# A change to a kernel

A Trainium2 kernel in Tile. Each change is traced through the code before it is run; then its result is given, and at the end why.

## The inputs

From the reference program:

~~~python
D_MODEL = 2048
BATCH = 1
SEQ = 512
DEPTH = 1
ATTN_HEADS = 8
ATTN_HEAD_DIM = 128
ATTN_WIDTH = ATTN_HEADS * ATTN_HEAD_DIM
Q_BLOCK = 128
SSM_WIDTH = D_MODEL // 4
SSM_GROUP = 16
SSM_GROUPS = SSM_WIDTH // SSM_GROUP
SSM_STATE = 64
DT_MIN = 1e-3
DT_MAX = 1e-1
N_BRANCHES = 2
PEER_HEADS = 8
PEER_N_KEYS = 128
PEER_N_EXPERTS = PEER_N_KEYS * PEER_N_KEYS
PEER_QUERY_DIM = 256
PEER_HALF_DIM = PEER_QUERY_DIM // 2
PEER_TOPK = 16
PEER_CHUNK = 128
N_MOD = 6
RMS_EPS = 1e-6
NEG_INF = -1e30
IN_SIZES = (ATTN_WIDTH, ATTN_WIDTH, ATTN_WIDTH, ATTN_HEADS, SSM_WIDTH, D_MODEL, D_MODEL)
IN_WIDTH = sum(IN_SIZES)
IN_SPLIT_POINTS = tuple(int(v) for v in np.cumsum(IN_SIZES)[:-1])
kernel_name = "hybrid_s5_fox_peer_block"
~~~

The reference program's inputs, by name, type and shape:

~~~text
x: float32 [1, 512, 2048]
c: float32 [1, 2048]
w_ada: float32 [1, 2048, 12288]
b_ada: float32 [1, 12288]
norm1_w: float32 [1, 2048]
w_in: float32 [1, 2048, 7688]
b_forget: float32 [1, 8]
q_norm_w: float32 [1, 128]
k_norm_w: float32 [1, 128]
ssm_A_re: float32 [1, 32, 64]
ssm_A_im: float32 [1, 32, 64]
ssm_log_dt: float32 [1, 32]
ssm_B_re: float32 [1, 32, 64, 16]
ssm_B_im: float32 [1, 32, 64, 16]
ssm_C_re: float32 [1, 32, 16, 64]
ssm_C_im: float32 [1, 32, 16, 64]
ssm_D: float32 [1, 32, 16]
w_glu: float32 [1, 512, 512]
b_glu: float32 [1, 512]
w_ssm_up: float32 [1, 512, 2048]
w_attn_up: float32 [1, 1024, 2048]
w_out: float32 [1, 2048, 2048]
norm2_w: float32 [1, 2048]
w_peer_q: float32 [1, 2048, 2048]
peer_sub_keys: float32 [1, 8, 2, 128, 128]
peer_u: float32 [1, 16384, 2048]
peer_v: float32 [1, 16384, 2048]
~~~

## The kernel

This version passes the check below. Parts that the changes do not touch are left out, as marked.

~~~python
from contextlib import ExitStack
import concourse.bass as bass
import concourse.tile as tile
from concourse import mybir
from concourse.masks import make_identity
F32 = mybir.dt.float32
F32R = mybir.dt.float32r
I32 = mybir.dt.int32
U32 = mybir.dt.uint32
BF = mybir.dt.bfloat16
AF = mybir.ActivationFunctionType
ALU = mybir.AluOpType
PSUM = bass.MemoryType.PSUM
DRAM = bass.MemoryType.DRAM
P = 128
S = 512
D = 2048
KT = D // P
NH = 8
TT = S // P
EPS = 1e-6
NEG = -1e30
TM = S - P
NX = 32
TS = P + NX
TD = S - TS
REP = P // NX if NX else 0
NSX = NX
XS = 0.8
XV = 0.4
PV = 5
GH = 7
VB = 3
LN = 3
VF = 3
LG = 8
WP = 7
XP = 5
TODO = ('', 't', 't', 'g', 't', 'g', 't', 'g')
PE_ROWS = (2, 3, 5, 6, 7, 12)
NA = 3
XT = 5
WT = (0, 1)
NT = 4
W3 = 0
WV = ()
ST = 1
S0 = 75
RS = (0, 1, 3, 4, 5, 6, 7)
SH = (0,) * 8 + (2,) * 8
TW = -(-TD // 32) * 32
CH = [(c, min(P, TD - c)) for c in range(0, TD, P)]
PI = 3.14159265358979
TWO_PI_HI = 6.28125
TWO_PI_MID = 0.0019350051879882812
TWO_PI_LO = 3.0199159819567e-07
MAGIC = 12582912.0
class Builder:
    def __init__(self, ctx, tc, a, out, dbg=None, stop=None):
        self.ctx, self.tc, self.nc, self.a, self.out = ctx, tc, tc.nc, a, out
        self.dbg = dbg or {}
        self.stop = stop
        self.uid = 0
        self.early = []
        self.bg = []
    def pool(self, es, name, bufs=1, space=None, side=None, **kw):
        k = dict(name=name, bufs=bufs, **kw)
        if space is not None:
            k["space"] = space
        if side is not None:
            k["side"] = side
        return es.enter_context(self.tc.tile_pool(**k))
    def t(self, pool, shape, dt=F32, tag=None, bufs=None):
        self.uid += 1
        k = {}
        if bufs is not None:
            k["bufs"] = bufs
        return pool.tile(list(shape), dt, tag=tag, name=f"{tag}_{self.uid}", **k)
    def dump(self, name, ap):
        if name in self.dbg:
            dst, f = self.dbg[name]
            self.nc.sync.dma_start(f(dst), ap)
    def mm3(self, ps, lhi, llo, rhi, rlo, start, stop):
        mm = self.nc.tensor.matmul
        mm(ps, lhi, rhi, start=start, stop=False)
        mm(ps, lhi, rlo, start=False, stop=False)
        mm(ps, llo, rhi, start=False, stop=stop)
    def split(self, hi, lo, src, lo_eng=None):
        nc = self.nc
        nc.scalar.copy(hi, src)
        return (lo_eng or nc.vector).tensor_sub(lo, src, hi.bitcast(F32))
    def wload(self, w2d, k0, nk, c0, cols, perm=None):
        nc = self.nc
        wf = self.t(self.wpool, [P, nk, cols], F32, "wf")
        if perm == "cols":
            n = cols // 4
            for k in range(nk):
                nc.sync.dma_start(wf[:, k].rearrange("p (g c) -> p g c", g=4),
                                  w2d[(k0 + k) * P:(k0 + k + 1) * P].rearrange("p (g c) -> p g c", g=4)
                                  [:, :, c0:c0 + n])
        else:
            nc.sync.dma_start(wf, w2d[k0 * P:(k0 + nk) * P, c0:c0 + cols].rearrange("(k p) c -> p k c", p=P))
        return wf
    def wunit(self, w2d, k0, nk, c0, cols, perm=None):
        with self.tc.high_priority(4000):
            wf = self.early.pop(0) if self.early else self.wload(w2d, k0, nk, c0, cols, perm)
            hi = self.t(self.wpool, [P, nk, cols], F32R, "whi", bufs=2)
            lo = self.t(self.wpool, [P, nk, cols], F32R, "wlo", bufs=2)
            if perm == "cols":
                for k in range(nk):
                    a, b = (w[:, k].rearrange("p (n g c) -> p n g c", g=4, c=32) for w in (hi, lo))
                    self.split(a, b, wf[:, k].rearrange("p (g n c) -> p n g c", g=4, c=32))
            else:
                self.split(hi, lo, wf)
        return hi, lo
    def background(self, *gens):
        self.bg.extend(gens)
    def tick(self):
        for b in self.bg:
            b[2] += b[1]
            while b[2] >= 1 and b[0]:
                b[2] -= 1
                try:
                    next(b[0][0])
                except StopIteration:
                    b[0].pop(0)
                    b[2] += 1
    def flush(self, b):
        while b[0]:
            for _ in b[0].pop(0):
                pass
    def proj(self, w2d, nk, c0, cols, act, pool, tag):
        nn = cols // P
        ps = [self.t(pool, [P, S], F32, tag) for _ in range(nn)]
        for k0 in range(0, nk, 4):
            hi, lo = self.wunit(w2d, k0, 4, c0, cols)
            for n in range(nn):
                for k in range(4):
                    ah, al = act(k0 + k)
                    c = slice(n * P, (n + 1) * P)
                    self.mm3(ps[n], hi[:, k, c], lo[:, k, c], ah, al, k0 + k == 0, k0 + k == nk - 1)
            self.tick()
        return ps
    def proj_tok(self, w2d, nk, c0, act, pool, tag):
        mm = self.nc.tensor.matmul
        ps = [self.t(pool, [P, 2, 256], F32, tag) for _ in range(2)]
        for k0 in range(0, nk, 4):
            hi, lo = self.wunit(w2d, k0, 4, c0, 256)
            for t in range(TT):
                o = ps[t // 2][:, t % 2, :]
                for k in range(4):
# ... lines 152 to 155 left out
                    mm(o, al, hi[:, k, :], start=False, stop=kk == nk - 1, skip_group_check=True)
            self.tick()
        return ps
    def exp_small(self, pool, x, shape, tag):
        V = self.nc.vector
# ... lines 161 to 165 left out
        V.tensor_scalar(n, x, 1.4426950408889634, None, op0=ALU.mult)
        yield
        V.tensor_scalar(n, n, MAGIC, None, op0=ALU.add)
        yield
        V.tensor_scalar(n, n, MAGIC, None, op0=ALU.subtract)
# ... lines 171 to 182 left out
        V.tensor_scalar(n, n, 127.0, None, op0=ALU.add)
# ... lines 184 to 186 left out
        V.tensor_scalar(e, e, 23, None, op0=ALU.arith_shift_left)
# ... lines 188 to 190 left out
    def rsqrt(self, r, v, tmp):
        nc = self.nc
        nc.scalar.activation(r, v, AF.Sqrt)
        nc.vector.reciprocal(r, r)
        nc.vector.tensor_mul(tmp, r, r)
        nc.vector.tensor_mul(tmp, tmp, v)
        nc.vector.tensor_scalar(tmp, tmp, -0.5, 1.5, op0=ALU.mult, op1=ALU.add)
        nc.vector.tensor_mul(r, r, tmp)
# ... lines 199 to 236 left out
    def ada(self, m, q, pool, bufs=None, tag="adaw"):
# ... lines 238 to 253 left out
    def mcol(self, m, k):
        return self.modc[:, m * KT + k:m * KT + k + 1]
    def pcol(self, m, k):
        return self.modp[:, (m - 2) * KT + k:(m - 2) * KT + k + 1]
    def permute(self, pool, m0, n):
# ... lines 259 to 262 left out
        rows = self.t(pool, [r, P], F32, "pmr", bufs=1)
        nc.scalar.copy(rows, tp[0:r])
        nc.sync.dma_start(self.md[m0 - 2:m0 - 2 + n].rearrange("m (k c) -> (m k) c", c=P), rows)
        back = self.t(pool, [r, 4, 32], F32, "pmb", bufs=1)
# ... lines 267 to 272 left out
    def start(self, es, w_u, then):
        nc, V, G = self.nc, self.nc.vector, self.nc.gpsimd
# ... lines 275 to 281 left out
        for q in range(4):
            for n in range(KT):
# ... lines 284 to 286 left out
                if q and n in WT:
                    seq.append(("w", q - 1, WT.index(n)))
        at = len(seq) - W3
        seq[at:at] = [("w", 3, c) for c in range(2)]
        tiles = {}
        free = [(ap, "adaw", NA)] * NA + [(self.wpool, "wf", None)] * 3
        def load():
            while seq and (free or seq[0][0] == "x"):
                key = seq.pop(0)
                if key[0] == "x":
                    t = self.t(xp, [P, D], F32, "xt", bufs=TT)
# ... lines 298 to 313 left out
        def take(*key):
            t, slot = tiles.pop(key)
            free.append(slot)
            return t
# ... lines 318 to 393 left out
        def share(q, ws):
            for n in range(4):
                hi, lo = ws[n // 2]
                cc = slice(n % 2 * P, (n % 2 + 1) * P)
                for k in range(4):
                    kk = 4 * q + k
                    ah, al = self.h[kk]
                    self.mm3(ups[n], hi[:, k, cc], lo[:, k, cc], ah, al, kk == 0, kk == KT - 1)
                    yield
        first = self.s5_loads()
        load()
        s5 = self.s5_setup(first)
        for _ in range(S0):
# ... lines 407 to 444 left out
        for _ in pend:
            pass
        for _ in s5:
# ... lines 448 to 470 left out
    def s5_setup(self, loads):
        nc, a, cp = self.nc, self.a, self.cpool
        J = 16
# ... lines 474 to 488 left out
        def nt(tag):
            return self.t(self.s5w, [P, J], F32, tag)
# ... lines 491 to 634 left out
    def s5_tile(self, m, jj, bt, u):
# ... lines 636 to 643 left out
        def v(x):
            return x.rearrange("p (c t) -> p c t", c=4)
        V = nc.vector
# ... lines 647 to 674 left out
        def v(x):
            return x.rearrange("p (c t) -> p c t", c=4)
# ... lines 677 to 747 left out
    def v_tok(self, pss):
        out = []
        for b in range(2):
            v = self.t(self.apool, [P, 2, 256], F32, "a")
            self.nc.scalar.copy(v, pss[b])
            out.append(v)
        return out
# ... lines 755 to 764 left out
        def score(t):
            n = (t + 1) * P
            q0 = slice(t * P, n)
            sm = self.t(ap, [P, 2], F32, "sm", bufs=4)
            ps = self.t(self.ptp, [P, S], F32, "tp")
            nc.tensor.matmul(ps[:, 0:n], q[:, q0], k[:, 0:n], start=True, stop=True)
            s = ss[t] = self.t(ap, [P, S], F32, "S", bufs=3)
            nc.vector.scalar_tensor_tensor(s[:, 0:n], ps[:, 0:n], self.cq[:, t, h:h + 1], ncum[:, 0:n],
                                           op0=ALU.add, op1=ALU.add)
            nc.vector.tensor_add(s[:, q0], s[:, q0], self.mask)
            nc.vector.tensor_reduce(sm[:, 0:1], s[:, 0:n], op=ALU.max, axis=mybir.AxisListType.X, negate=True)
            nc.scalar.activation(s[:, 0:n], s[:, 0:n], AF.Exp, bias=sm[:, 0:1], accum_out=sm[:, 1:2])
            nc.vector.reciprocal(sm[:, 1:2], sm[:, 1:2])
            nc.scalar.activation(s[:, 0:n], s[:, 0:n], AF.Copy, scale=sm[:, 1:2])
        def trans(t):
            n = (t + 1) * P
            s = ss.pop(t)
            pt = self.t(self.ptp, [P, S], F32, "tp")
            for j in range(t + 1):
                nc.tensor.transpose(pt[:, j * P:(j + 1) * P], s[:, j * P:(j + 1) * P], self.ident)
            pT = pts[t] = self.t(ap, [P, S], F32, "PT", bufs=2)
            nc.scalar.copy(pT[:, 0:n], pt[:, 0:n])
        def value(t):
            pT = pts.pop(t)
            po = self.t(self.ptp, [P, P], F32, "tp")
            c = slice((h % 2) * P, (h % 2) * P + P)
            for j in range(t + 1):
                nc.tensor.matmul(po, v[j // 2][:, j % 2, c], pT[:, j * P:(j + 1) * P], start=j == 0, stop=j == t)
            nc.scalar.copy(y[:, t * P:(t + 1) * P], po)
# ... lines 794 to 805 left out
        gs = []
# ... lines 807 to 824 left out
    def gates(self, jp, pool, tag):
        nc, w = self.nc, self.a["w_in"][0]
        r = []
        for base in (3592, 5640):
            ps = self.proj(w, KT, base + jp * 256, 256, lambda k: self.h[k], self.pmm, "mm")
            for i in range(2):
                sg = self.t(pool, [P, S], F32, tag)
                nc.scalar.activation(sg, ps[i], AF.Sigmoid)
                r.append(sg)
        return r
    def merge(self, jp, sg, ys, ya):
        nc = self.nc
        pu = self.proj(self.a["w_ssm_up"][0], 4, jp * 256, 256, lambda k: ys[k], self.pmx, "mx")
        for i in range(2):
            nc.vector.tensor_mul(sg[i], sg[i], pu[i])
        pa = self.proj(self.a["w_attn_up"][0], 8, jp * 256, 256, lambda k: ya[k], self.pmx, "mx")
        for i in range(2):
            nc.vector.tensor_mul(sg[2 + i], sg[2 + i], pa[i])
            m = self.t(self.apool, [P, S], F32, "a")
            nc.gpsimd.tensor_add(m, sg[i], sg[2 + i])
            self.dump(f"mg{jp * 2 + i}", m)
            self.mg.append(m)
    def wout(self, es):
# ... lines 848 to 858 left out
        def load(q):
            xl = self.t(rp, [P, 16, P], F32, "xl", bufs=2)
            for g in (0, 2, 1, 3):
                nc.sync.dma_start(xl[g * 32:(g + 1) * 32], x2t[g, :, :, q * P:(q + 1) * P])
            xls.append(xl)
        load(0)
        for q in range(4):
# ... lines 866 to 875 left out
            for i in range(4):
# ... lines 877 to 881 left out
                if n == 0:
                    nc.scalar.activation(self.sacc, x2, AF.Square)
                elif n == KT - 1:
                    self.slast = self.t(self.n2p, [P, S], F32, "dg")
                    nc.scalar.activation(self.slast, x2, AF.Square)
# ... lines 887 to 895 left out
    def rows(self, row, src, n, e):
# ... lines 897 to 902 left out
        for gi, m in ((0, P), (1, NX)):
            if m:
                nc.scalar.copy(row[0:m, gi, :, k4 * 32:k4 * 32 + 32], tp[0:m, gi].rearrange("p (g c) -> p g c", g=4))
        if k4 == 3:
            for gi, m in ((0, P), (1, NX)):
# ... lines 908 to 910 left out
    def norm2(self, hss):
        nc, rp = self.nc, self.n2p
        ps = self.t(self.ptp, [P, TT], F32, "tp")
        for t in range(TT):
            for i, sq in enumerate((self.sacc, self.slast)):
                nc.tensor.matmul(ps[:, t:t + 1], sq[:, t * P:(t + 1) * P], self.ones[:, 0:1], start=i == 0, stop=i == 1)
        ms, rs, tm = (self.t(rp, [P, TT], F32, f"n2{x}") for x in range(3))
        nc.vector.tensor_scalar(ms, ps, 1.0 / D, EPS, op0=ALU.mult, op1=ALU.add)
        self.rsqrt(rs, ms, tm)
        dg = self.t(rp, [P, S], F32, "dg").rearrange("p (t c) -> p t c", t=TT)
        for t in range(TT):
            nc.vector.tensor_scalar(dg[:, t], self.ident, rs[:, t:t + 1], None, op0=ALU.mult)
        rb = self.t(self.pA, [P, S], F32, "A", bufs=2)
        for t in range(TT):
            nc.tensor.matmul(rb[:, t * P:(t + 1) * P], self.ones, dg[:, t], start=True, stop=True)
        a2 = self.t(rp, [P, KT], F32, "a2")
        nc.vector.scalar_tensor_tensor(a2, self.modp[:, 2 * KT:3 * KT], 1.0, self.col1[:, 112:128],
                                       op0=ALU.add, op1=ALU.mult)
        self.h2 = []
        self.h2s = []
        yield
        hfs = []
        def scaled(k):
            if k < KT:
                hf = self.t(rp, [P, S], F32, "hf", bufs=3)
                nc.vector.scalar_tensor_tensor(hf, self.x2[k], a2[:, k:k + 1], rb, op0=ALU.mult, op1=ALU.mult)
                hfs.append(hf)
        scaled(0)
        for k in range(KT):
            scaled(k + 1)
            hf, sh = hfs.pop(0), self.pcol(3, k)
            for pool, c, dst in ((self.h2p, slice(P, S), self.h2), (self.h2sp, slice(0, P), self.h2s)):
                n = c.stop - c.start
                hi, lo = self.t(pool, [P, n], F32R, "hi", bufs=KT), self.t(pool, [P, n], F32R, "lo", bufs=KT)
                nc.scalar.activation(hi, hf[:, c], AF.Identity, bias=sh)
                nc.vector.scalar_tensor_tensor(lo, hf[:, c], sh, hi.bitcast(F32), op0=ALU.add, op1=ALU.subtract)
                dst.append((hi, lo))
            hs = self.t(rp, [P, TS], F32, "hs", bufs=4)
            nc.gpsimd.tensor_scalar(hs, hf[:, 0:TS], 1.0, sh, op0=ALU.mult, op1=ALU.add)
            hss.append(hs)
            yield
    def norm2_rows(self, hss):
        for k in range(KT):
            if k % 4 == 0:
                row = self.t(self.n2p, [P, 2, 4, P], F32, "row", bufs=1)
            self.rows(row, hss.pop(0), k, 0)
            yield
    def top16(self, l, pool, n):
        V = self.nc.vector
        for v, i, src in l:
            V.max(out=v[:, 0:8], in_=src)
        for v, i, src in l:
            V.max_index(i[:, 0:8], v[:, 0:8], src)
        ws = [self.t(pool, [P, n], F32, "tk", bufs=2) for _ in l]
        for w, (v, i, src) in zip(ws, l):
            V.match_replace(out=w, in_to_replace=v[:, 0:8], in_values=src, imm_value=-3.0e38)
        for w, (v, i, src) in zip(ws, l):
            V.max(out=v[:, 8:16], in_=w)
        for w, (v, i, src) in zip(ws, l):
            V.max_index(i[:, 8:16], v[:, 8:16], w)
    def routes(self, es, norm, rows, opened, early):
        nc, V, G = self.nc, self.nc.vector, self.nc.gpsimd
        pq = self.pool(es, "pq", 1, PSUM)
        w2 = self.a["w_peer_q"][0]
        mm = nc.tensor.matmul
        wfs, ws, todo = {}, {}, []
        NU = NH * 4
        def load(u):
            if u < NU:
                wfs[u] = self.t(self.wpool, [P, 4, 256], F32, "wf")
                for g in (0, 2, 1, 3):
                    r0, c0 = g * S + u % 4 * P, u // 4 * 256
                    nc.sync.dma_start(wfs[u][g * 32:(g + 1) * 32],
                                      w2[r0:r0 + P, c0:c0 + 256].rearrange("(k p) c -> p k c", p=32))
        def split(u):
            if u < NU:
                hi = self.t(self.wpool, [P, 4, 256], F32R, "whi", bufs=2)
                lo = self.t(self.wpool, [P, 4, 256], F32R, "wlo", bufs=2)
                self.split(hi, lo, wfs.pop(u), G)
                ws[u] = hi, lo
                load(u + 3)
        def tick():
            while todo:
                try:
                    next(todo[0])
                    return
                except StopIteration:
                    todo.pop(0)
        self.skn = []
        def keys(h):
            if h < NH:
                skn = self.t(self.h2sp, [P, 2, P], F32, "skn", bufs=2)
                nc.sync.dma_start(skn, self.a["peer_sub_keys"][0][h].rearrange("t n d -> n t d"))
                self.skn.append(skn)
# ... lines 1005 to 1008 left out
        for _ in range(LN):
            next(norm)
        for h in range(NH):
            pd = [self.t(pq, [P, TM], F32, "pd", bufs=3) for n in range(2)]
            pss = self.t(pq, [P, 256], F32, "ps", bufs=1)
            for j in range(4):
                hi, lo = ws.pop(4 * h + j)
                split(4 * h + j + 1)
                if j == 3:
# ... lines 1018 to 1020 left out
                def dense(n, k):
                    kk = 4 * j + k
                    c = slice(n * P, (n + 1) * P)
                    a, b = self.h2[kk]
                    self.mm3(pd[n], hi[:, k, c], lo[:, k, c], a, b, kk == 0, kk == KT - 1)
                def first(k):
                    kk = 4 * j + k
                    a, b = self.h2s[kk]
                    mm(pss, a, hi[:, k], start=kk == 0, stop=False)
                    mm(pss, a, lo[:, k], start=False, stop=False)
                    mm(pss, b, hi[:, k], start=False, stop=kk == KT - 1)
                if h == 0:
                    for k in range(4):
                        for n in range(2):
                            dense(n, k)
                        first(k)
                        next(norm, None)
                        next(rows)
                    continue
                for n in range(2):
                    for k in range(4):
                        dense(n, k)
                    tick()
                for k in range(4):
                    first(k)
                tick()
            if h == 0:
                ep = opened()
                rt = self.rt = [self.t(self.rtp, [P, TT, NH, 16], F32, f"rt{x}") for x in range(3)]
                iota = self.t(ep, [P, 16], F32, "io16")
                G.iota(iota, pattern=[[1, 16]], base=0, channel_multiplier=0, allow_small_or_imprecise_dtypes=True)
            qs = self.t(ep, [P, 2, P], F32, "qs", bufs=2)
            qt = self.t(ep, [P, 2, S], F32, "qt", bufs=2)
            for i in range(2):
                nc.scalar.copy(qt[:, i, P:S], pd[i])
            nc.scalar.copy(qs.rearrange("p t d -> p (t d)"), pss)
            todo.append(self.choose(h, ep, qs, qt, iota))
        return (x for g in todo for x in g)
    def choose(self, h, ep, qs, qt, iota):
        nc, V, G = self.nc, self.nc.vector, self.nc.gpsimd
        mm = nc.tensor.matmul
        rt = self.rt
        skn = self.skn.pop(0)
        yield
        tp = self.t(self.ptp, [P, 2, 2, P], F32, "tp")
        for i in range(2):
            nc.tensor.transpose(tp[:, 0, i], qs[:, i], self.ident)
        for i in range(2):
            nc.tensor.transpose(tp[:, 1, i], skn[:, i], self.ident)
        skt = self.t(ep, [P, 2, P], F32, "skt", bufs=2)
        nc.scalar.copy(qt[:, :, 0:P], tp[:, 0])
        nc.scalar.copy(skt, tp[:, 1])
        yield
        sv = self.t(ep, [P, TT, 2, 16], F32, "sv", bufs=2)
        si = self.t(ep, [P, TT, 2, 16], U32, "si", bufs=2)
        scs = []
        for i in range(2):
            pc = self.t(self.ptp, [P, TT, P], F32, "tp")
            for t in range(TT):
                mm(pc[:, t], qt[:, i, t * P:(t + 1) * P], skt[:, i], start=True, stop=True)
            sc = self.t(ep, [P, TT, P], F32, "sc", bufs=2)
            nc.scalar.copy(sc, pc)
            scs.append(sc)
        yield
        for i in range(2):
            for t in range(0, TT, 2):
                self.top16([(sv[:, t + e, i], si[:, t + e, i], scs[i][:, t + e]) for e in range(2)], ep, P)
                yield
        tv = self.t(ep, [P, TT, 16], F32, "tv", bufs=2)
        ti = self.t(ep, [P, TT, 16], U32, "ti", bufs=2)
        for t in range(0, TT, 2):
            l = []
            for e in range(t, t + 2):
                cd = self.t(ep, [P, 16, 16], F32, "cd", bufs=2)
                V.tensor_tensor(cd, sv[:, e, 0, :, None].to_broadcast([P, 16, 16]),
                                sv[:, e, 1, None, :].to_broadcast([P, 16, 16]), op=ALU.add)
                l.append((tv[:, e], ti[:, e], cd.rearrange("p a b -> p (a b)")))
            yield
            self.top16(l, ep, 256)
            yield
        w = rt[2][:, :, h, :]
        sm = self.t(ep, [P, TT, 1], F32, "smx", bufs=2)
        tv2 = self.t(ep, [P, TT, 16], F32, "tv2", bufs=2)
        V.tensor_sub(tv2, tv, tv[:, :, 0:1].to_broadcast([P, TT, 16]))
        sf = self.t(ep, [P, TT, 2, 16], F32, "sf", bufs=2)
        V.tensor_copy(sf, si)
        es = []
        for i in range(2):
            u = self.t(ep, [P, TT, 16], U32, "ru", bufs=2)
            V.tensor_scalar(u, ti, 4 if i == 0 else 15, None,
                            op0=ALU.logical_shift_right if i == 0 else ALU.bitwise_and)
            f = self.t(ep, [P, TT, 16], F32, "rf", bufs=2)
            V.tensor_copy(f, u)
            eq = self.t(ep, [P, TT * 16, 16], F32, "eq", bufs=2)
            V.tensor_tensor(eq, f.rearrange("p t s -> p (t s)")[:, :, None].to_broadcast([P, TT * 16, 16]),
                            iota[:, None, :].to_broadcast([P, TT * 16, 16]), op=ALU.is_equal)
            e4 = eq.rearrange("p (t s) r -> p t s r", t=TT)
            G.tensor_mul(e4, e4, sf[:, :, i, None, :].to_broadcast([P, TT, 16, 16]))
            es.append(e4)
        yield
        nc.scalar.activation(tv2, tv2, AF.Exp)
        yield
        for i in range(2):
            V.tensor_reduce(rt[i][:, :, h, :], es[i], op=ALU.add, axis=mybir.AxisListType.X)
        V.tensor_reduce(sm, tv2, op=ALU.add, axis=mybir.AxisListType.X)
        V.reciprocal(sm, sm)
        V.tensor_mul(w, tv2, sm.to_broadcast([P, TT, 16]))
    def spread(self, es, rt):
        nc, V, G = self.nc, self.nc.vector, self.nc.gpsimd
        sp = self.pool(es, "spread", side="right")
        iota = self.t(sp, [P, P], F32, "io")
        if TW > TD:
            G.memset(iota, 0.0)
            for r in range(0, TW - TD, 4):
                n = min(4, TW - TD - r)
                nc.sync.dma_start(self.wd[:, :, TD + r:TD + r + n],
                                  iota[:, None, 0:n * 32].to_broadcast([P, 4, n * 32]).rearrange(
                                      "p g (t c) -> p g t c", c=32))
        G.iota(iota, pattern=[[1, P]], base=0, channel_multiplier=0, allow_small_or_imprecise_dtypes=True)
        f2 = [r.rearrange("p t h s -> p t (h s)") for r in rt]
        cols = []
        for i in range(3):
            tp = self.t(self.ptp, [P, TM], F32, "tp")
            for t in range(1, TT):
                nc.tensor.transpose(tp[:, (t - 1) * P:t * P], f2[i][:, t], self.ident)
            c = self.t(sp, [P, TD], F32, f"col{i}")
            nc.scalar.copy(c, tp[:, NX:TM])
            cols.append(c)
        V.scalar_tensor_tensor(self.idf, f2[0][:, 0:2], 128.0, f2[1][:, 0:2], op0=ALU.mult, op1=ALU.add)
# ... lines 1150 to 1156 left out
        B = 4
        io = iota[:, None, :].to_broadcast([P, B, P])
        NG = TD // B
        built = []
        ev = None
        def col(i, n):
            return cols[i][:, n * B:(n + 1) * B, None].to_broadcast([P, B, P])
        for n in range(NG + 2):
# ... lines 1165 to 1183 left out
            if n >= 2:
                la, rb = built.pop(0)
                e = (n - 2) % 2
                ps = self.t(self.pep, [P, B, P], F32, "V", bufs=4)
                if e == 0:
                    ev = self.t(sp, [P, 4, 2 * B, 32], F32, "ev", bufs=2)
                for q in range(B):
                    nc.tensor.matmul(ps[:, q], la[:, q], rb[:, q], start=True, stop=True)
                nc.scalar.copy(ev[:, :, e * B:(e + 1) * B].rearrange("p g q c -> p q g c"),
                               ps.rearrange("p q (g c) -> p q g c", g=4))
                if e:
# ... lines 1195 to 1197 left out
    def gathered(self, gp):
        nc, V, G = self.nc, self.nc.vector, self.nc.gpsimd
        u, v = self.a["peer_u"][0], self.a["peer_v"][0]
        NS = NH * 16
        groups = [(NS, self.ids, self.rt[2][:, 0].rearrange("p h s -> p (h s)"))]
        if NX:
            groups.append((NSX, self.idxi, self.idx[:, 1]))
        todo = []
        for gi, (n, ids, _) in enumerate(groups):
            todo += [(src, ids, s) for src in (u, v) for s in range(n)] + [(None, gi, 0)]
        q = []
        def ahead():
            if todo:
                src, ids, s = todo.pop(0)
                g = self.t(gp, [P, D], F32, "g", bufs=3)
                if src is None:
                    nc.sync.dma_start(g[0:NX if ids else P], self.hx[P if ids else 0:TS if ids else P, 1])
                else:
                    G.indirect_dma_start(out=g, out_offset=None, in_=src,
                                         in_offset=bass.IndirectOffsetOnAxis(ap=ids[:, s:s + 1], axis=0))
                q.append(g)
        used = [0]
        def ahead_g():
            while used[0]:
                used[0] -= 1
                ahead()
        self.ahead_g = ahead_g
        def rows(e, gi):
            t = self.t(gp, [P, D], F32, "big", bufs=1)
            if gi == 0:
                nc.sync.dma_start(t, self.hx[0:P, e])
            else:
                for r in range(REP):
                    nc.sync.dma_start(t[r * NX:(r + 1) * NX], self.hx[P:TS, e])
            return t
        hr = rows(0, 0)
        for _ in range(3):
            ahead()
        yield
        for gi, (n, _, w) in enumerate(groups):
# ... lines 1238 to 1242 left out
            for s in range(n):
                g = q.pop(0)
                V.scalar_tensor_tensor(g, g, 1.0, hr, op0=ALU.mult, op1=ALU.mult, accum_out=av[:, s:s + 1])
                used[0] += 1
                yield
            nc.scalar.activation(av, av, AF.Gelu)
            yield
            V.tensor_mul(av, av, w)
            acc = self.t(gp, [P, D], F32, "big", bufs=1)
            for s in range(n):
                g = q.pop(0)
                if s == 0:
                    V.tensor_scalar(acc, g, av[:, 0:1], None, op0=ALU.mult)
# ... lines 1256 to 1260 left out
            if gi:
                rsum = self.t(gp, [P, NX], F32, "rsum")
                V.tensor_copy(rsum, self.ident[:, 0:NX])
                for r in range(1, REP):
                    V.tensor_add(rsum, rsum, self.ident[:, r * NX:(r + 1) * NX])
            x2 = q.pop(0)
            for c4 in range(4):
                c = slice(c4 * S, (c4 + 1) * S)
# ... lines 1269 to 1289 left out
    def experts(self, route):
        nc, V, G = self.nc, self.nc.vector, self.nc.gpsimd
        E = 128
        ND0 = self.nd0
        up = self.up
        with ExitStack() as es:
# ... lines 1296 to 1299 left out
            def load_u(i):
                if i < E:
                    t = ufs[i] = self.t(up, [P, 4, S], F32, "uf", bufs=2)
                    for g in (0, 2, 1, 3):
                        nc.sync.dma_start(t[g * 32:(g + 1) * 32], u[i, g])
            def load_v(n):
                if n >= 2 * E - 8:
                    n = {0: 0, 2: 2, 4: 4, 6: 6}.get(n - 2 * E + 8)
                    if n is not None:
                        t = self.t(up, [P, 4, S], F32, "uf", bufs=2)
                        nc.sync.dma_start(t, v2[E // 4 - 1, :, :, n * 256:(n + 2) * 256])
                        for i in range(2):
                            vfs[2 * E - 8 + n + i] = t[:, :, i * 256:(i + 1) * 256]
                else:
                    t = vfs[n] = self.t(vp, [P, 4, 256], F32, "vf", bufs=VF)
                    nc.sync.dma_start(t, v2[n // 8, :, :, (n % 8) * 256:(n % 8 + 1) * 256])
            def split_v(n):
                if n < 4 * E:
                    vhi = self.t(vp, [P, 4, P], F32R, "vhi", bufs=VB)
                    vlo = self.t(vp, [P, 4, P], F32R, "vlo", bufs=VB)
                    self.split(vhi, vlo, vfs[n // 2][:, :, n % 2 * P:n % 2 * P + P], G)
                    vsp[n] = vhi, vlo
                    if n % 2:
                        vfs.pop(n // 2)
                        load_v(n // 2 + VF)
            def trans_u(i, c):
                ut = self.t(up, [P, 4, P], F32, "ut", bufs=2)
                V.transpose(ut.rearrange("p k (b e) -> p k b e", e=32),
                            ufs[i][:, :, c * P:(c + 1) * P].rearrange("p b (k e) -> p k b e", e=32))
                hi = self.t(up, [P, 4, P], F32R, "uhi", bufs=5)
                lo = self.t(up, [P, 4, P], F32R, "ulo", bufs=5)
                self.split(hi, lo, ut, V if c % 2 == 0 and i >= ND0 else G)
                if c == 3:
                    ufs.pop(i)
                    load_u(i + 2)
                return hi, lo
            def score(i, c, hl):
                for k in range(4):
                    kk = 4 * c + k
                    a, b = (x[:, NX:TM] for x in self.h2[kk])
                    self.mm3(pas[i], hl[0][:, k], hl[1][:, k], a, b, kk == 0, kk == KT - 1)
            def gelu(i, f=AF.Gelu):
                ga = self.t(up, [P, TD], F32, "ga", bufs=4)
                nc.scalar.activation(ga, pas.pop(i), f)
                return ga
            pas = {}
            def scores(i, cur, mid):
                nxt = []
                pas[i] = self.t(self.pA, [P, TD], F32, "A", bufs=2)
                for c in range(4):
                    score(i, c, cur[c])
                    if i + 1 < E:
                        nxt.append(trans_u(i + 1, c))
                    mid(c)
                return gelu(i, AF.Copy), nxt
            wts = {}
            def load_w(i):
                if i < E:
                    wt = wts[i] = self.t(vp, [P, TW], F32, "wt", bufs=3)
                    nc.sync.dma_start(wt, self.wd[i].rearrange("g (t j) c -> (g t) (j c)", t=32))
            def times(ga, i):
                pw = self.t(vp, [P, TW], F32, "wT", bufs=1)
                V.transpose(pw.rearrange("p (t j) -> p j t", t=32), wts.pop(i).rearrange("p (j c) -> p j c", c=32))
                V.tensor_mul(ga, ga, pw[:, 0:TD])
                load_w(i + 3)
            def halves(ga):
                ghi = self.t(ep, [P, TD], F32R, "ghi", bufs=GH)
                glo = self.t(ep, [P, TD], F32R, "glo", bufs=7)
                self.split(ghi, glo, ga)
                return ghi, glo
            def value(quad, gs, dt):
                vhi, vlo = vsp.pop(16 * quad + dt)
                po = self.t(self.pep, [P, TD], F32, "V", bufs=4)
                for e in range(4):
                    self.mm3(po, vhi[:, e], vlo[:, e], gs[e][0], gs[e][1], e == 0, e == 3)
                if quad == 0:
                    nc.scalar.copy(acc[:, dt], po)
                else:
                    V.tensor_add(acc[:, dt], acc[:, dt], po)
                split_v(16 * quad + dt + VB)
            nxt = []
            def early(j):
                if j < 2:
                    load_u(j)
                else:
                    for c in (0, 1) if j == 2 else (2, 3):
                        nxt.append(trans_u(0, c))
            rest = route(early)
            n = 0
            def deferred(tick):
                nonlocal n, nxt
                ga, nxt = scores(n, nxt, lambda c: tick())
                nc.sync.dma_start(self.gd[n], ga)
                n += 1
            def last():
                next(rest, None)
            while n < self.prep:
                deferred(last)
            for _ in rest:
                pass
            self.end_routes()
            self.pep = self.pool(es, "pep", 1, PSUM)
            gat = self.gathered(self.pool(es, "gath", side="right"))
            def step(*_):
                next(gat, None)
            vp = self.pool(es, "exv")
            for i in range(VF):
                load_v(i)
            with ExitStack() as ds:
                spread = self.spread(ds, self.rt)
                deferred(lambda: None)
                next(spread)
                left, k = TD // 4 + 2, 4 * (ND0 - 3 - n)
                credit = 0.0
                def mid():
                    nonlocal credit, k
                    credit += left / k
                    while credit > 0.5:
                        credit -= 1
                        next(spread, None)
                    self.ahead_g and self.ahead_g()
                self.ahead_g = None
                while n < ND0 - 3:
                    deferred(mid)
                    step()
                for _ in spread:
                    pass
            ep = self.pool(es, "ex")
            acc = self.t(ep, [P, KT, TD], F32, "acc")
            for i in range(3):
                load_w(i)
            gas = []
            def load_ga(i):
                if i < ND0:
                    ga = self.t(up, [P, TD], F32, "ga", bufs=4)
                    nc.sync.dma_start(ga, self.gd[i])
                    gas.append(ga)
            load_ga(0)
            while n < ND0:
                deferred(self.ahead_g)
                step()
            for i in range(VB):
                split_v(i)
            if True:
                for i in range(1, 3):
                    load_ga(i)
                prev, gs = [], []
                extra = 0.0
                for i in range(E):
                    full = i >= ND0
                    extra += XS if full else XV
                    more = extra >= 1
                    extra -= more
                    if full:
                        pas[i] = self.t(self.pA, [P, TD], F32, "A", bufs=2)
                        cur, nxt = nxt, []
                        todo = dict(enumerate(TODO))
                        if not more:
                            todo[XP] = ""
                    else:
                        todo = {5: "g", 7: "g" if more else ""}
                    for p in range(0 if full else 4, 8):
                        if not full and p == PV:
                            ga = gas.pop(0)
                            nc.scalar.activation(ga, ga, AF.Gelu)
                            times(ga, i)
                            load_ga(i + 3)
                        if p < 4:
                            score(i, p, cur[p])
                            if p == 3:
                                ga = gelu(i)
                        elif i >= 4:
                            value(i // 4 - 1, prev, 4 * (i % 4) + p - 4)
                        self.ahead_g()
                        if full and p == WP:
                            times(ga, i)
                        w = todo.get(p, "") if i >= 4 else ""
                        if i < 4:
                            w = ""
                        for x in w:
                            if x == "g" and (i < E - 1 or p < LG):
                                step()
                            elif x == "t" and i + 1 < E:
                                nxt.append(trans_u(i + 1, len(nxt)))
                    gs.append(halves(ga))
                    if i % 4 == 3:
                        prev, gs = gs, []
                xs = []
                def load_x(dt):
                    if dt < KT:
                        x = self.t(up, [P, S], F32, "uhi", bufs=5)
                        src = self.x2d[dt // 4, 4 * (dt % 4):4 * (dt % 4) + 4]
                        nc.sync.dma_start(x[:, 0:TD], src.rearrange("k c t -> (k c) t"))
                        xs.append(x)
                def finish(q):
                    for t, (c, n) in enumerate(CH):
                        ps = self.t(self.ptp, [P, 4, P], F32, "tp")
                        for d in range(4):
                            nc.tensor.transpose(ps[0:n, d], acc[:, 4 * q + d, c:c + n], self.ident)
                        o = self.t(up, [P, S], F32, "ulo", bufs=5)
                        nc.scalar.copy(o[0:n], ps[0:n].rearrange("p d c -> p (d c)"))
                        nc.sync.dma_start(self.out[0, TS + c:TS + c + n, q * S:(q + 1) * S], o[0:n])
                for dt in range(4):
                    load_x(dt)
                for dt in range(KT):
                    value(E // 4 - 1, prev, dt)
                    V.scalar_tensor_tensor(acc[:, dt], acc[:, dt], self.mcol(5, dt), xs.pop(0)[:, 0:TD],
                                           op0=ALU.mult, op1=ALU.add)
                    load_x(dt + 4)
                    self.ahead_g()
                    step()
                    if dt % 4 == 1 and dt > 4:
                        finish(dt // 4 - 1)
                for _ in gat:
                    self.ahead_g()
                finish(3)
    def build(self):
# ... lines 1517 to 1520 left out
        self.yd = [self.t(self.dram, [P, S], F32, f"yd{h}") for h in range(NH)]
        self.x2d = self.t(self.dram, [4, KT, 32, TD], F32, "x2d")
        self.md = self.t(self.dram, [3, D], F32, "md")
        self.nd0 = 24
        self.gd = [self.t(self.dram, [P, TD], F32, f"gd{i}") for i in range(self.nd0)]
        self.hx = self.t(self.dram, [TS, 2, D], F32, "hx")
        self.wd = self.t(self.dram, [P, 4, TW, 32], F32, "wd")
# ... lines 1528 to 1607 left out
        self.ids = self.t(self.rtp, [P, P], I32, "ids")
        if NX:
            self.idx = self.t(self.rtp, [P, 2, NSX], F32, "idx")
            self.idxi = self.t(self.rtp, [P, NSX], I32, "idxi")
        self.h2p = self.pool(left, "h2d")
        self.up = self.pool(left, "up")
        e1 = ctx.enter_context(ExitStack())
        self.h2sp = self.pool(e1, "h2s")
        pmx.close()
        ppm.close()
        self.pA = self.pool(ctx, "pA", 1, PSUM)
        def opened():
            n2.close()
            apool.close()
            return self.pool(e1, "ep")
        def end_routes():
            e1.close()
            right.close()
        self.end_routes = end_routes
        hss = []
        norm = self.norm2(hss)
        self.prep = 6
        with tc.manual_schedule():
            self.experts(lambda early: self.routes(e1, norm, self.norm2_rows(hss), opened, early))
def make(tc, args, out, dbg=None, stop=None):
    with ExitStack() as ctx:
        Builder(ctx, tc, args, out, dbg, stop).build()
_INS = ["x", "c", "w_ada", "b_ada", "norm1_w", "w_in", "b_forget", "q_norm_w", "k_norm_w",
        "ssm_A_re", "ssm_A_im", "ssm_log_dt", "ssm_B_re", "ssm_B_im", "ssm_C_re", "ssm_C_im", "ssm_D",
        "w_glu", "b_glu", "w_ssm_up", "w_attn_up", "w_out", "norm2_w", "w_peer_q", "peer_sub_keys",
        "peer_u", "peer_v"]
def kernel(**inputs):
    import numpy as np
    from concourse import bacc
    from concourse.bass_utils import run_bass_kernel_spmd
    nc = bacc.Bacc("TRN2", target_bir_lowering=False, num_devices=1)
    arrays, args = {}, {}
    for name in _INS:
        arr = np.ascontiguousarray(inputs[name])
        arrays[f"in_{name}_dram"] = arr
        args[name] = nc.dram_tensor(f"in_{name}_dram", arr.shape, mybir.dt.from_np(arr.dtype),
                                    kind="ExternalInput").ap()
    out = nc.dram_tensor("out_0_dram", (1, S, D), F32, kind="ExternalOutput").ap()
# ... lines 1651 to 1655 left out
~~~

## The check

Each version is built for the chip and then run in the instruction-level simulator with its race detector on. The run must end, and the outputs must be finite and agree with the reference within bounds. A version can fail by a data race, a semaphore race, a deadlock, NaN or inf, wrong values, a read of memory that it has not written, or a refusal by the build. The simulator fills memory that was never written with NaN and refuses most reads of bytes that still belong to an earlier tile. Tile gives a tile its slot at its first write; tiles of one tag take their slots in the order in which the code first writes them, while other ready work may be reordered; a deadlock over slots is found when the kernel is built.

## Change 1, to the kernel above

~~~diff
--- before.py
+++ after.py
@@ -29,8 +29,8 @@
 XS = 0.8
 XV = 0.4
 PV = 5
-GH = 7
 VB = 3
+QA = -4
 LN = 3
 VF = 3
 LG = 8
@@ -1088,15 +1088,16 @@
                 yield
         tv = self.t(ep, [P, TT, 16], F32, "tv", bufs=2)
         ti = self.t(ep, [P, TT, 16], U32, "ti", bufs=2)
-        for t in range(0, TT, 2):
+        def pairs(t):
             l = []
             for e in range(t, t + 2):
                 cd = self.t(ep, [P, 16, 16], F32, "cd", bufs=2)
                 V.tensor_tensor(cd, sv[:, e, 0, :, None].to_broadcast([P, 16, 16]),
                                 sv[:, e, 1, None, :].to_broadcast([P, 16, 16]), op=ALU.add)
                 l.append((tv[:, e], ti[:, e], cd.rearrange("p a b -> p (a b)")))
-            yield
-            self.top16(l, ep, 256)
+            return l
+        for t in range(0, TT, 2):
+            self.top16(pairs(t), ep, 256)
             yield
         w = rt[2][:, :, h, :]
         sm = self.t(ep, [P, TT, 1], F32, "smx", bufs=2)
@@ -1117,11 +1118,14 @@
             e4 = eq.rearrange("p (t s) r -> p t s r", t=TT)
             G.tensor_mul(e4, e4, sf[:, :, i, None, :].to_broadcast([P, TT, 16, 16]))
             es.append(e4)
-        yield
+            if i == 0:
+                yield
         nc.scalar.activation(tv2, tv2, AF.Exp)
         yield
         for i in range(2):
             V.tensor_reduce(rt[i][:, :, h, :], es[i], op=ALU.add, axis=mybir.AxisListType.X)
+            if i == 0:
+                yield
         V.tensor_reduce(sm, tv2, op=ALU.add, axis=mybir.AxisListType.X)
         V.reciprocal(sm, sm)
         V.tensor_mul(w, tv2, sm.to_broadcast([P, TT, 16]))
@@ -1357,14 +1361,17 @@
                 if i < E:
                     wt = wts[i] = self.t(vp, [P, TW], F32, "wt", bufs=3)
                     nc.sync.dma_start(wt, self.wd[i].rearrange("g (t j) c -> (g t) (j c)", t=32))
-            def times(ga, i):
+            def weights(i):
                 pw = self.t(vp, [P, TW], F32, "wT", bufs=1)
                 V.transpose(pw.rearrange("p (t j) -> p j t", t=32), wts.pop(i).rearrange("p (j c) -> p j c", c=32))
-                V.tensor_mul(ga, ga, pw[:, 0:TD])
                 load_w(i + 3)
+                return pw[:, 0:TD]
+            def times(ga, i):
+                V.tensor_mul(ga, ga, weights(i))
+            def pair():
+                return self.t(ep, [P, TD], F32R, "ghi", bufs=7), self.t(ep, [P, TD], F32R, "glo", bufs=7)
             def halves(ga):
-                ghi = self.t(ep, [P, TD], F32R, "ghi", bufs=GH)
-                glo = self.t(ep, [P, TD], F32R, "glo", bufs=7)
+                ghi, glo = pair()
                 self.split(ghi, glo, ga)
                 return ghi, glo
             def value(quad, gs, dt):
@@ -1434,18 +1441,52 @@
                     ga = self.t(up, [P, TD], F32, "ga", bufs=4)
                     nc.sync.dma_start(ga, self.gd[i])
                     gas.append(ga)
-            load_ga(0)
+            def weigh(i):
+                ga = gas.pop(0)
+                nc.scalar.activation(ga, ga, AF.Gelu)
+                times(ga, i)
+                load_ga(i + 3)
+                return ga
+            prev, gs = [], []
+            def quad():
+                late = mul = None
+                for i in range(6):
+                    if late:
+                        V.tensor_sub(*late)
+                        late = None
+                        load_ga(i + 1)
+                    if mul:
+                        V.tensor_mul(*mul)
+                        ghi, glo = pair()
+                        nc.scalar.copy(ghi, mul[0])
+                        late = glo, mul[0], ghi.bitcast(F32)
+                        prev.append((ghi, glo))
+                        mul = None
+                    if i < 4:
+                        ga = gas.pop(0)
+                        nc.scalar.activation(ga, ga, AF.Gelu)
+                        mul = ga, ga, weights(i)
+                    yield
+            at = 4 * (n - ND0)
+            first = quad()
+            def tick():
+                nonlocal at
+                self.ahead_g()
+                if at >= QA:
+                    next(first, None)
+                at += 1
+            for i in range(3):
+                load_ga(i)
             while n < ND0:
-                deferred(self.ahead_g)
+                deferred(tick)
                 step()
             for i in range(VB):
                 split_v(i)
+            for _ in first:
+                pass
             if True:
-                for i in range(1, 3):
-                    load_ga(i)
-                prev, gs = [], []
                 extra = 0.0
-                for i in range(E):
+                for i in range(4, E):
                     full = i >= ND0
                     extra += XS if full else XV
                     more = extra >= 1
@@ -1460,23 +1501,17 @@
                         todo = {5: "g", 7: "g" if more else ""}
                     for p in range(0 if full else 4, 8):
                         if not full and p == PV:
-                            ga = gas.pop(0)
-                            nc.scalar.activation(ga, ga, AF.Gelu)
-                            times(ga, i)
-                            load_ga(i + 3)
+                            ga = weigh(i)
                         if p < 4:
                             score(i, p, cur[p])
                             if p == 3:
                                 ga = gelu(i)
-                        elif i >= 4:
+                        else:
                             value(i // 4 - 1, prev, 4 * (i % 4) + p - 4)
                         self.ahead_g()
                         if full and p == WP:
                             times(ga, i)
-                        w = todo.get(p, "") if i >= 4 else ""
-                        if i < 4:
-                            w = ""
-                        for x in w:
+                        for x in todo.get(p, ""):
                             if x == "g" and (i < E - 1 or p < LG):
                                 step()
                             elif x == "t" and i + 1 < E:
@@ -1626,7 +1661,7 @@
         self.end_routes = end_routes
         hss = []
         norm = self.norm2(hss)
-        self.prep = 6
+        self.prep = 5
         with tc.manual_schedule():
             self.experts(lambda early: self.routes(e1, norm, self.norm2_rows(hss), opened, early))
 def make(tc, args, out, dbg=None, stop=None):
~~~

### Trace

1. Hunks in order.
- Constants: `GH` removed, `QA = -4` added.
- `choose`, first hunk: the `cd` builds move into `pairs(t)`; two yields go. Tags `cd`, `tk`, `tv`, `ti` are unchanged.
- `choose`, second hunk: one yield moves into the `i` loop (tags `ru`, `rf`, `eq`), and one is added between the two reduces into `rt`.
- `weights`, `times`, `pair`: `wT` (bufs 1), `wt` (bufs 3), `ghi` and `glo` (bufs 7).
- `weigh`, `quad`, `tick`: experts 0 to 3 are weighted inside the last deferred trips. Three `load_ga` come up front. Tag `ga` has bufs 4; `gd` is DRAM.
- Main loop starts at `i = 4`; the `i < 4` guards go.
- `self.prep` goes from 6 to 5.

2. Yield count of `choose`. Before: 1+1+1+4, then 4 in the pair loop, then 2, giving 13. After: 7+2+1+1+1 = 12. `routes` calls `tick` 3 times per `j`, so 12 per head for h = 1 to 7, 84 in all. A finished generator is popped within the same tick, so its tail costs none. After 84 ticks `choose(6)` stands at its twelfth yield. `rest` then holds the tail of `choose(6)` and all of `choose(7)`.

3. Do `qs` and `qt` (bufs 2) still free in time? Head h+2 writes them after the ticks of head h+1. By then `choose(h)` has run all 12 segments, and its last read of `qt` (`mm(pc[:, t], qt...)`) lies in segment 3. For `eq` (bufs 2): the tail of `choose(h)` reduces `es[1]` in the first tick of the next head, before `choose(h+1)` writes its `eq` in segment 10. `skn` is now popped no later than before; the lines calling `keys` are left out. No slot is claimed ahead of its readers.

4. `prep = 5`: five deferred trips give 20 calls of `last`, and `rest` needs 12 plus the tail; `for _ in rest` drains any remainder. Then `deferred(lambda: None)` runs n = 5, leaving n = 6. `k = 4 * (21 - 6) = 60`, and `left = 352 // 4 + 2 = 90`. The credit is 1.5 per call over 60 calls, 90 steps, against `NG + 2 = 90` trips; `for _ in spread` finishes it. All writes of `wd` are traced before `load_w(0)`.

5. Timing of `quad`. At n = 21, `at = 4 * (21 - 24) = -12`. Trips 21 and 22 tick with `at` from -12 to -5, below `QA`. Trip 23 ticks with -4 to -1, so `quad` steps 0 to 3 run inside `scores(23)`. Steps 4 and 5 run in `for _ in first`.

6. Tag `ga`, 4 slots, in code order. G0, G1, G2 are the loads of `gd[0..2]`, written long before by `deferred`; three slots are held.
- `gelu(21, AF.Copy)` writes D21 in the fourth slot, and `dma_start(self.gd[n], ga)` is its only reader. D22 waits for that DMA, which needs nothing later.
- Tick 0: Gelu on G0, `weights(0)`. Tick 1: multiply G0, `ghi0`; Gelu on G1.
- Tick 2: `tensor_sub` is the last read of G0, then `load_ga(3)` writes G3. Tick 3: the last read of G1, then `load_ga(4)`.
- D23 is written with G2, G3, G4 live: four tiles, which fits.
- Step 4: last read of G2, then `load_ga(5)`. Step 5: last read of G3, then `load_ga(6)`.
Could a strict rotation of slots put D22 behind G0, whose readers come later on ScalarE? Tile takes slots from the free pool of the tag, and the slot of D21 frees on its store DMA alone. The count never exceeds 4.

7. Contents of `gas`. Loads are appended as 0, 1, 2, then `i + 1` at steps 2 to 5, giving 3, 4, 5, 6. Pops at steps 0 to 3 take 0, 1, 2, 3; G3 was appended at step 2, before its pop at step 3. The loop starts with [4, 5, 6]. `weigh(4)` pops 4 and loads 7 into the fourth slot. `weigh(20)` loads 23, stored by `deferred` at n = 23, and `weigh(23)` pops the last one. Every index matches its expert.

8. `wT` has one slot, and the multiply is delayed by a step. Does `weights(i)` overwrite `pw` before it is read? Within step i, `V.tensor_mul(*mul)` on the previous `pw` is traced before the `V.transpose` in `weights(i)`. Both run on VectorE; the Trainium skill, page "PSUM — Partial Sum Buffer", gives that queue as strict FIFO. The reader therefore is not stuck behind the transpose that wants its slot. `weights(4)` first comes in `weigh(4)`, after the multiply of step 4. `wts`: 0 to 2 are preloaded, and `weights(0..3)` load 3 to 6, each after the transpose that frees a slot.

9. Cross-engine chain in tick 2. VectorE: sub (needs `ghi0` from ScalarE in tick 1), multiply G1 (needs the Gelu of tick 1), transpose. ScalarE: copy `ghi1` (needs that multiply), then Gelu on G2. The sync queue holds `load_ga(3)` and `load_w(5)`, which wait on VectorE work traced earlier. Every wait points backwards in trace order, so no cycle forms. The neighbouring `trans_u(24, c)` work touches other tags.

10. Values and operands. `nc.scalar.copy(ghi, mul[0])` followed by `V.tensor_sub(glo, ga, ghi.bitcast(F32))` are the two instructions of `split`, on SBUF operands starting at partition 0. `ghi` and `glo` are `[128, 352]`. The sequence Gelu, multiply, split equals the old `times` and `halves`. `prev` receives four pairs at steps 1 to 4, and `glo3` is written at step 5, before `value(0, prev, 0)`. The generator has ended before `prev, gs = gs, []` rebinds the name.

11. `ghi` and `glo`, 7 slots. `prev` holds 4, and i = 4, 5, 6 add 3. The `halves` of i = 7 follows `value(0, prev, 15)`, the last read of the first four. That stays within 7.

12. Removed trips i = 0 to 3. They made `ahead_g` calls but no `value` or `step` call, and `tick` still calls `ahead_g`. `extra` starts at 0 for i = 4 instead of 0.6, which shifts at most one gather step; `for _ in gat` drains the rest. One more `step()` runs in the `mid` loop (15 against 14). `gathered` and `spread` are partly left out. `nxt` for i = 24 still comes from `scores(23)`. `split_v(0..2)` precedes the first `value`.

13. Space: no tag or bufs count changes. `ep` is opened before `quad` is defined, and PSUM tags are untouched.

14. Weighing. No printed line shows a fault. The riskiest new access is `load_ga(i + 1)` into the `ga` tag during trip 23; the `V.tensor_sub(*late)` just before it is the last read of an older tile, so three tiles are live after each load. The remaining risk lies in the shifted `keys` and gather timing, where lines are left out. The version is expected to pass.

Verdict before the run: it passes the check (chance of passing: 84 in 100).

### Result

The version passed the check.

## Why change 1 passed

A near version deadlocked:

~~~text
DeadlockException: Deadlock detected!
Tile ga_3310_17424 (needed by I-17425, InstDMACopy from kernel.py::1442) is waiting for a slot of tag 'ga' of pool 'up' (bufs=4); all of that tag's slots are held by ga_3269_17234, ga_3270_17236, ga_3271_17238, ga_3301_17390.
If the tiles on a line above must be live at the same time, raise bufs= for their tag or give some of them another tag.
  line 1686, in kernel: with tile.TileContext(nc) as tc:
~~~

From that version to this one:

~~~diff
--- before.py
+++ after.py
@@ -31,5 +31,5 @@
 PV = 5
 VB = 3
-QA = -6
+QA = -4
 LN = 3
 VF = 3
@@ -1455,4 +1455,5 @@
                         V.tensor_sub(*late)
                         late = None
+                        load_ga(i + 1)
                     if mul:
                         V.tensor_mul(*mul)
@@ -1466,5 +1467,4 @@
                         nc.scalar.activation(ga, ga, AF.Gelu)
                         mul = ga, ga, weights(i)
-                        load_ga(i + 3)
                     yield
             at = 4 * (n - ND0)
~~~

The tight place is tag `ga` (`bufs=4`) while `quad` runs inside `scores`. The rule comes from the message and the code: a fifth `ga` tile needs a free slot, and one of the four holders must have a last reader that can run without waiting for a `ga` slot itself, which a reader traced before that write ensures.

Here `QA = -4` puts `quad` steps 0 to 3 in trip n = 23. Each `load_ga(i + 1)` directly follows `V.tensor_sub(*late)`, the last read of an older tile, so the loads leave three tiles live. The fourth slot serves `gelu(i, AF.Copy)`, whose store to `gd` frees it.

In the near version `load_ga(i + 3)` stands at the end of the step and `QA = -6` starts `quad` in trip 22. Step 0 loads `gd[3]` into the fourth slot. Step 1 loads `gd[4]` while the tiles of experts 0 to 3 are all live, since expert 0 is last read by `tensor_sub` in step 2. The message shows a DMA into `ga_3310_17424` waiting on three consecutive tiles and one later tile, likely the three preloads and `gd[3]`. Step 2 comes after `gelu(22, AF.Copy)`, which also needs a `ga` slot and likely stands on ScalarE ahead of the `uhi` copies that trip 23 needs. The message prints the waiting tile, its DMA (line 1442, the `dma_start` in `load_ga`) and the four holders, not the rest of the cycle. That build gives no program.

On a chip. No chip run of this version is shown, and a pass in the simulator leaves that open.

The trace in hindsight. Step 6 decided it: three `ga` tiles live after each load, four with the copy of trip 23, each `load_ga(i + 1)` behind the last read. The counts recompute: 13 and 12 yields, 84 ticks, 60 calls at 1.5, `at` from -12, 15 trips against 14. Step 6's free-pool claim was stated without a code line; the build passing agrees with it. Steps 3, 4 and 12 rested on left-out lines (`keys` calls, `spread`, `gathered`); the result settles those doubts for the simulator only.

To carry over. When prefetch loads move into a loop that also writes tiles of the same tag, count live tiles of that tag against `bufs` at each first write in code order. Check that each load stands after the last read of the tile whose slot it needs, including reads delayed by a step.
